# A change to a kernel

A Trainium2 kernel in raw Bass. Each change is traced through the code before it is run; then its result is given, and at the end why.

## The inputs

From the reference program:

~~~python
D_MODEL = 1024
BATCH = 1
SEQ = 512
DEPTH = 1
CTX_LEN = 256
GRID_W = 64
RET_HEADS = 8
RET_DK = 64
RET_DV = 64
QK_WIDTH = RET_HEADS * RET_DK
RET_WIDTH = RET_HEADS * RET_DV
RET_CHUNK = 128
ROPE_PAIRS_PER_AXIS = RET_DK // 4
ROPE_BASE = 10000.0
FNET_GROUPS = 4
FNET_GROUP_DIM = 128
FNET_WIDTH = FNET_GROUPS * FNET_GROUP_DIM
MIX_WIDTH = RET_WIDTH + FNET_WIDTH
Q_OFF = 0
K_OFF = Q_OFF + QK_WIDTH
V_OFF = K_OFF + QK_WIDTH
G_OFF = V_OFF + RET_WIDTH
F_OFF = G_OFF + RET_WIDTH
IN_WIDTH = F_OFF + FNET_WIDTH
PEER_HEADS = 8
PEER_D_KEY = 256
PEER_N_KEYS = 128
PEER_N_EXPERTS = PEER_N_KEYS * PEER_N_KEYS
PEER_TOPK = 16
PEER_BLOCK = 128
N_MOD = 6
EPS = 1e-6
kernel_name = 'hybrid_retention_fnet_peer_dit_layer'
_drawn_inputs = setup_inputs
def setup_inputs(seed: int = 0) -> dict:
    key = jax.random.key(seed)
    ks = jax.random.split(key, 24)
    f32 = jnp.float32
    def nrm(k, shape, scale):
        return jax.random.normal(k, shape, f32) * scale
    def gain(k, shape):
        return 1.0 + 0.05 * jax.random.normal(k, shape, f32)
    base_decay = -(5.0 + jnp.arange(RET_HEADS, dtype=f32)) * np.float32(np.log(2.0))
    return {
        'x': nrm(ks[0], (BATCH, SEQ, D_MODEL), 1.0),
        'c': nrm(ks[1], (BATCH, D_MODEL), 1.0),
        'ctx': nrm(ks[2], (BATCH, CTX_LEN, D_MODEL), 1.0),
        'c_ctx': nrm(ks[3], (D_MODEL,), 1.0),
        'w_ada': nrm(ks[4], (DEPTH, D_MODEL, N_MOD * D_MODEL), 0.5 * D_MODEL ** -0.5),
        'b_ada': nrm(ks[5], (DEPTH, N_MOD * D_MODEL), 0.01),
        'norm_pre_mix': gain(ks[6], (DEPTH, D_MODEL)),
        'norm_post_mix': gain(ks[7], (DEPTH, D_MODEL)),
        'w_in': nrm(ks[8], (DEPTH, D_MODEL, IN_WIDTH), D_MODEL ** -0.5),
        'ret_decay_fwd': base_decay[None, :] + nrm(ks[9], (DEPTH, RET_HEADS), 0.05),
        'ret_decay_bwd': base_decay[None, :] + nrm(ks[10], (DEPTH, RET_HEADS), 0.05),
        'ret_norm_gain': gain(ks[11], (DEPTH, RET_WIDTH)),
        'w_out': nrm(ks[12], (DEPTH, MIX_WIDTH, D_MODEL), MIX_WIDTH ** -0.5),
        'norm_pre_ffn': gain(ks[13], (DEPTH, D_MODEL)),
        'norm_post_ffn': gain(ks[14], (DEPTH, D_MODEL)),
        'peer_w_query': nrm(ks[15], (DEPTH, D_MODEL, PEER_HEADS * PEER_D_KEY), D_MODEL ** -0.5),
        'peer_sub_keys_1': nrm(ks[16], (DEPTH, PEER_N_KEYS, PEER_D_KEY // 2), (PEER_D_KEY // 2) ** -0.5),
        'peer_sub_keys_2': nrm(ks[17], (DEPTH, PEER_N_KEYS, PEER_D_KEY // 2), (PEER_D_KEY // 2) ** -0.5),
        'peer_u': nrm(ks[18], (DEPTH, PEER_N_EXPERTS, D_MODEL), D_MODEL ** -0.5),
        'peer_v': nrm(ks[19], (DEPTH, PEER_N_EXPERTS, D_MODEL), D_MODEL ** -0.5),
    }
def setup_inputs(seed=0):
    import zlib
    import numpy as np
    out = dict(_drawn_inputs(seed))
    spreads = {}
    factors = {'norm_post_ffn': 3.984}
    for name, (base, spread) in spreads.items():
        noise = np.random.default_rng([zlib.crc32(name.encode()), seed]).standard_normal(out[name].shape)
        drawn = base * np.exp(spread * noise) if base else spread * noise
        out[name] = jnp.asarray(drawn.astype(out[name].dtype))
    for name, factor in factors.items():
        out[name] = (out[name] * factor).astype(out[name].dtype)
    return out
~~~

## The kernel

This version passes the check below. Parts that the changes do not touch are left out, as marked.

~~~python
from contextlib import ExitStack
import numpy as np
import concourse.bass as bass
from concourse import mybir
F32 = mybir.dt.float32
F32R = mybir.dt.float32r
U32 = mybir.dt.uint32
F16 = mybir.dt.float16
ALU = mybir.AluOpType
ACT = mybir.ActivationFunctionType
AX = mybir.AxisListType.X
P = 128
D = 1024
KC = D // P
N = 512
TB = N // P
NCTX = 256
CB = NCTX // P
GRID_W = 64
HEADS = 8
DH = 64
PAIRS = HEADS // 2
# ... lines 23 to 55 left out
def build(nc, x, ctxt, cols, w_ada, w_in, w_out, w_q, keys, u_t, v_nat, rope, dft, dft_small, ident_in,
# ... lines 57 to 60 left out
    with es:
# ... lines 62 to 64 left out
        K = 1024
# ... lines 66 to 90 left out
        dec_rows = at("dec_rows", rA + 12 * K, [PAIRS, 2, P])
        ck_w = at("ck_w", rA + 16 * K, [2, CB, W512])
        state = [at("state_fwd", rA + 24 * K, [TB, PAIRS, P]), at("state_bwd", rF, [TB, PAIRS, P])]
# ... lines 94 to 96 left out
        ada_w = [at(f"ada_w{k}", rE + 8 * K * k if k < 4 else rF + 8 * K * (k - 4), [2 * D]) for k in range(KC)]
        mod_rows = at("mod_rows", rI, [2 * D])
# ... lines 99 to 112 left out
        scores = at("scores", rE, [HEADS, N])
# ... lines 114 to 117 left out
        cx = at("cx", rJ + 8 * K, [CB, D])
# ... lines 119 to 129 left out
        cv_sb = at("cv_sb", rG + 8 * K, [CB, W512])
        ck_sb = at("ck_sb", rG + 12 * K, [CB, W512])
        cT_hi = at("cT_hi", rB, [KC, NCTX], F32R)
        cT_lo = at("cT_lo", rB + 8 * K, [KC, NCTX], F32R)
        qT = at("qT", rB, [PAIRS, N])
        kT = at("kT", rB + 8 * K, [PAIRS, N])
        f_hi = at("f_hi", rI, [TB, W512], F32R)
        f_lo = at("f_lo", rI + 8 * K, [TB, W512], F32R)
        ret_hi = at("ret_hi", rI, [PAIRS, N], F32R)
        ret_lo = at("ret_lo", rI + 8 * K, [PAIRS, N], F32R)
        ret_sq = at("ret_sq", rI + 12 * K, [2, N])
        ret_rs = at("ret_rs", rA + 16 * K, [PAIRS, N])
        mix_r = at("mix_r", rF, [PAIRS, N])
# ... lines 143 to 153 left out
        ident = small("ident", [P])
        rope_sb = small("rope_sb", [TB, ROPE_KINDS, 32])
        csil = small("csil", [KC, 2])
# ... lines 157 to 171 left out
        ck_pos = small("ck_pos", [2, CB])
        ck_dec = small("ck_dec", [2, CB, HEADS])
# ... lines 174 to 177 left out
        chunk_dec = small("chunk_dec", [2, PAIRS])
# ... lines 179 to 182 left out
        mask = at("mask", tv_at, [HEADS, P])
# ... lines 184 to 195 left out
        ps = es.enter_context(nc.psum_tensor("ps", [P, 8, 512], F32))
# ... lines 197 to 199 left out
        ada_in = [sem(f"ada_in{k}") for k in range(KC)]
        part_in = [sem(f"part_in{i}") for i in range(PART_RING)]
        raw_in = [sem(f"raw_in{i}") for i in range(RAW)]
        ada_used, split_hi, split_lo, split_used = (
            sem("ada_used"), sem("split_hi"), sem("split_lo"), sem("split_used"))
        iotas, silu_done, lg_step = sem("iotas"), sem("silu_done"), sem("lg_step")
        ada_done, rows_out, modc_done, part_done = sem("ada_done"), sem("rows_out"), sem("modc_done"), sem("part_done")
# ... lines 207 to 216 left out
        dft1_done, y_r, y_l, dft2_done, four_r, four_l = (
            sem("dft1_done"), sem("y_r"), sem("y_l"), sem("dft2_done"), sem("four_r"), sem("four_l"))
        ret_step, ret_act, st_done, st_taken = sem("ret_step"), sem("ret_act"), sem("st_done"), sem("st_taken")
        kw_done, st_scaled, exp_step = sem("kw_done"), sem("st_scaled"), sem("exp_step")
        ckd_done, ckw_done = sem("ckd_done"), sem("ckw_done")
# ... lines 222 to 224 left out
        rsq_done, rsum_done, rms_done, rrt_done, rinv_done, normed, mixr_done, ret_r, ret_l = (
            sem("rsq_done"), sem("rsum_done"), sem("rms_done"), sem("rrt_done"), sem("rinv_done"), sem("normed"),
# ... lines 227 to 274 left out
        def _(sp):
# ... lines 276 to 287 left out
            for kc in range(KC):
                sp.dma_start(ada_w[kc][:], w_ada[kc * P:(kc + 1) * P, 0:2 * D]).then_inc(ada_in[kc], 16)
# ... lines 290 to 378 left out
        def _(pool):
# ... lines 380 to 383 left out
            pool.iota(ck_pos[:, 0, :], [[-P, CB]], base=NCTX - 1, channel_multiplier=-1,
                      allow_small_or_imprecise_dtypes=True).then_inc(iotas, 1)
            pool.iota(ck_pos[:, 1, :], [[P, CB]], base=0, channel_multiplier=1,
# ... lines 387 to 403 left out
            pool.wait_ge(dft1_done, 8)
# ... lines 405 to 421 left out
        def _(act):
# ... lines 423 to 425 left out
            act.dma_start(ident[:], ident_in).then_inc(ident_ld, 16)
# ... lines 427 to 430 left out
            act.activation(csil[:].rearrange("p c t -> p (c t)"), colp[:, C_C:C_BADA], ACT.Silu).then_inc(silu_done, 1)
# ... lines 432 to 443 left out
            squares([(cx[:, tb, :], TB + tb) for tb in range(CB)], None, TB)
            act.wait_ge(ms_done, 1)
            act.activation(rs[:, 0:6], ss[:, 0:6], ACT.Sqrt).then_inc(rt_done, 1)
# ... lines 447 to 452 left out
            act.wait_ge(ada_done, 1)
            act.activation(mod_rows[0:2, 0:D], ps[0:2, 0:2, :].rearrange("p a n -> p (a n)"),
                           ACT.Copy).then_inc(rows_out, 1)
            def round_unit(n):
                s = n
                raw_ready(act, n)
                if s < SPLIT:
                    act.wait_ge(ada_used, s + 1)
                if 20 <= s < 20 + SPLIT:
                    act.wait_ge(*((ret_done, 2), (ret_done, 4), (st_done, 2), (st_done, 2))[s - 20])
                if s >= SPLIT:
                    act.wait_ge(*unit_used(s - SPLIT))
                act.activation(ws_hi[s % SPLIT][:], raw[:, n % RAW, :], ACT.Copy).then_inc(split_hi, 1)
            def take_piece(p):
# ... lines 467 to 472 left out
                for cb in range(CB if p < 2 else 0):
                    src = ps[:, c_banks[p][cb], :]
                    act.activation([ck_sb, cv_sb][p][:, cb, :], src, ACT.Copy,
                                   scale=[DH ** -0.5, 1.0][p]).then_inc(proj_taken, 1)
            for p in range(n_proj):
                for j in range(4):
                    round_unit(4 * p + j)
# ... lines 480 to 502 left out
            round_dft(2)
            round_dft(3)
            act.wait_ge(tail_in, 32)
            act.activation(dfs_hi[:], dfs_raw[:], ACT.Copy).then_inc(dft_r, 1)
            take_piece(n_proj - 1)
            act.wait_ge(ckd_done, 4)
            act.activation(ck_dec[:], ck_dec[:], ACT.Exp).then_inc(ret_act, 1)
            act.activation(chunk_dec[:].rearrange("p d c -> p (d c)"), lg[:, 0:2 * PAIRS], ACT.Exp,
                           scale=float(P)).then_inc(ret_act, 1)
            act.wait_ge(expo_done, HEADS)
            act.activation(mask[:], mask[:], ACT.Exp).then_inc(mask_done, 1)
            def round_y(g):
                for t in range(2):
                    act.wait_ge(dft1_done, 2 * g + t + 1)
                    if g >= 2:
                        act.wait_ge(dft2_done, g - 1)
                    act.activation(y_hi[:, g % 2, t, :], ps[:, 2 * g + t, :], ACT.Copy).then_inc(y_r, 1)
            def round_four(g):
                act.wait_ge(dft2_done, g + 1)
                act.activation(four_hi[:, g, :], ps[:, 2 * g, :], ACT.Copy).then_inc(four_r, 1)
            round_y(0)
            round_y(1)
            round_four(0)
            round_y(2)
            round_four(1)
            round_y(3)
            round_four(2)
            round_four(3)
            if upto < 3:
                return
            def square(c2):
                act.wait_ge(ret_done, c2 + 1)
                if c2 >= 2:
                    act.wait_ge(rsum_done, c2 - 1)
                act.activation(ret_sq[:, c2 % 2, :], ps[:, 2 * c2 + 1, :], ACT.Square).then_inc(rsq_done, 1)
            act.wait_ge(dft1_done, 8)
            act.wait_ge(iotas, 7)
            for c2 in range(PAIRS):
# ... lines 541 to 555 stand in the diff
            round_unit(22)
            round_ret(0)
            round_ret(1)
            round_unit(23)
            round_ret(2)
            round_ret(3)
            if upto < 4:
                return
            for m in range(4):
                round_unit(24 + m)
            act.wait_ge(mixr_done, PAIRS)
            for r in range(2):
                for a in range(2):
                    act.wait_ge(gg_sum, 2 * r + a + 1)
                    act.activation(gg[:, r, a * 512:a * 512 + 512], ps[:, 4 * r + 2 * a + 1, :],
                                   ACT.Copy).then_inc(gg_step, 1)
            def square_y(tb):
                act.wait_ge(y_whole, tb + 1)
                if tb:
                    act.wait_ge(ysq_done, tb)
                act.activation(junk2[:, 0, :], y_banks[:, tb, :], ACT.Square,
                               accum_out=ss[:, tb:tb + 1]).then_inc(ysq_done, 1)
            def root_y(tb):
                act.wait_ge(yms_done, tb + 1)
                act.activation(rs[:, tb:tb + 1], ss[:, tb:tb + 1], ACT.Sqrt).then_inc(yrt_done, 1)
            def square_x(tb):
                act.wait_ge(x2_done[1 - tb // 2], tb % 2 + 1)
                if tb:
                    act.wait_ge(xsq_done, tb)
                act.activation(junk2[:, 1, :], x2[:, tb, :], ACT.Square, accum_out=ss[:, 4 + tb:5 + tb]).then_inc(xsq_done, 1)
            def root_x(tb):
                act.wait_ge(xms_done, tb + 1)
                act.activation(rs[:, 4 + tb:5 + tb], ss[:, 4 + tb:5 + tb], ACT.Sqrt).then_inc(xrt_done, 1)
            for m in range(3):
                round_unit(28 + m)
            for tb in range(TB):
                square_y(tb)
                root_y(tb)
# ... lines 594 to 603 left out
            for m in range(2 * PH):
                if m >= 3:
                    round_unit(28 + m)
# ... lines 607 to 673 left out
            def root(tb):
                act.wait_ge(fms_done, tb + 1)
                act.activation(rs[:, tb:tb + 1], ss[:, tb:tb + 1], ACT.Sqrt).then_inc(frt_done, 1)
# ... lines 677 to 684 left out
        def _(dve):
# ... lines 686 to 696 left out
            lgs(dve.reciprocal(lgt[:, 5, :], lgt[:, 3, :]))
# ... lines 698 to 705 left out
            dve.reciprocal(rs[:, 0:6], rs[:, 0:6]).then_inc(rs_done, 1)
# ... lines 707 to 709 left out
            for tb in range(CB):
                dve.tensor_scalar(cx[:, tb, :], cx[:, tb, :], rs[:, TB + tb:TB + tb + 1], None, ALU.mult).then_inc(xn_done, 1)
            msteps = [0]
            def modulation(bank, bada, gain):
                sh = ps[:, bank, 0:2 * KC].rearrange("p (c t) -> p c t", t=2)
                sc = ps[:, bank, 2 * KC:4 * KC].rearrange("p (c t) -> p c t", t=2)
                dve.tensor_tensor(mod_b[:], sh, colp[:, bada:bada + KC].unsqueeze(2).broadcast_to([P, KC, 2]),
                                  ALU.add).then_inc(mod_step, 1)
                dve.tensor_tensor(mod_t[:], sc, colp[:, bada + KC:bada + 2 * KC].unsqueeze(2).broadcast_to([P, KC, 2]),
# ... lines 719 to 721 left out
                dve.scalar_tensor_tensor(mod_a[:], mod_t[:], 1.0,
                                         colp[:, gain:gain + KC].unsqueeze(2).broadcast_to([P, KC, 2]),
# ... lines 724 to 729 left out
            dve.wait_ge(ada_done, 1)
            dve.tensor_copy(mod_rows[0:2, D:2 * D], ps[0:2, 2:4, :].rearrange("p a n -> p (a n)")).then_inc(rows_out, 1)
# ... lines 732 to 736 left out
            def rest_unit(n):
                dve.wait_ge(split_hi, n + 1)
                dve.tensor_tensor(ws_lo[n % SPLIT][:], raw[:, n % RAW, :], ws_hi[n % SPLIT][:].bitcast(F32),
                                  ALU.subtract).then_inc(split_lo, 1)
# ... lines 741 to 750 left out
            def add_parts(i):
                for u in part_group(i):
                    g, kc = divmod(u, KC)
                    dve.wait_ge(part_in[u % PART_RING], 16 * (u // PART_RING + 1))
                    if kc == 0:
                        dve.tensor_scalar(part_acc[g][:], part_w[u % PART_RING][:], csil[:, kc, 0:1], None,
                                          ALU.mult).then_inc(part_done, 1)
                    else:
                        dve.wait_ge(part_done, u)
                        dve.scalar_tensor_tensor(part_acc[g][:], part_w[u % PART_RING][:], csil[:, kc, 0:1],
                                                 part_acc[g][:], ALU.mult, ALU.add).then_inc(part_done, 1)
            for j in range(4):
                if j == 0:
                    rest_unit(0)
# ... lines 765 to 768 left out
                if j < 3:
                    rest_unit(j + 1)
# ... lines 771 to 773 left out
            def rope_all(t, kind):
                for tb in range(TB):
                    s = tb % 2
                    src = t[:, tb, :].rearrange("p (h a r) -> p h a r", h=HEADS, a=2)
                    one = rope_tmp[:, s, 0, :].rearrange("p (h a r) -> p h a r", h=HEADS, a=2)
                    two = rope_tmp[:, s, 1, :].rearrange("p (h a r) -> p h a r", h=HEADS, a=2)
                    def table(k):
                        return rope_sb[:, tb, kind + k, :].unsqueeze(1).broadcast_to([P, HEADS, 32])
# ... lines 782 to 792 left out
            for p in range(n_proj + 1):
                for j in range(4 if 0 < p < n_proj else 0):
                    rest_unit(4 * p + j)
# ... lines 796 to 817 left out
                if p == 4:
                    dve.wait_ge(proj_taken, 20)
                    rope_all(q_sb, 0)
            if upto < 2:
                return
            for m in range(4):
                dve.wait_ge(dft_r, m + 1)
                dve.tensor_tensor(dft_lo[:, 2 * m:2 * m + 2, :], dft_raw[:, 2 * m:2 * m + 2, :],
                                  dft_hi[:, 2 * m:2 * m + 2, :].bitcast(F32), ALU.subtract).then_inc(dft_l, 1)
            dve.wait_ge(dft_r, 5)
            dve.tensor_tensor(dfs_lo[:], dfs_raw[:], dfs_hi[:].bitcast(F32), ALU.subtract).then_inc(dft_l, 1)
            def rest_y(g):
                for t in range(2):
                    dve.wait_ge(y_r, 2 * g + t + 1)
                    dve.tensor_tensor(y_lo[:, g % 2, t, :], ps[:, 2 * g + t, :], y_hi[:, g % 2, t, :].bitcast(F32),
                                      ALU.subtract).then_inc(y_l, 1)
            def rest_four(g):
                dve.wait_ge(four_r, g + 1)
                dve.tensor_tensor(four_lo[:, g, :], ps[:, 2 * g, :], four_hi[:, g, :].bitcast(F32),
                                  ALU.subtract).then_inc(four_l, 1)
            dve.wait_ge(iotas, 7)
            for d in range(2):
                for jb in range(CB):
                    dve.tensor_scalar(ck_dec[:, d, jb, :], lg[:, 8 + 8 * d:16 + 8 * d], ck_pos[:, d, jb:jb + 1], None,
                                      ALU.mult).then_inc(ckd_done, 1)
            dve.tensor_scalar(r_fwd[:], delta[:], 0.0, None, ALU.max).then_inc(ret_step, 1)
            dve.tensor_scalar(r_bwd[:], delta[:], -1.0, 0.0, ALU.mult, ALU.max).then_inc(ret_step, 1)
            dve.wait_ge(ret_step, 2)
            for h in range(HEADS):
                dve.tensor_scalar(mask[:, h, :], r_bwd[:], lg[:, 16 + h:17 + h], None, ALU.mult).then_inc(exp_step, 1)
            for h in range(HEADS):
                dve.wait_ge(exp_step, h + 1)
                dve.scalar_tensor_tensor(mask[:, h, :], r_fwd[:], lg[:, 8 + h:9 + h], mask[:, h, :], ALU.mult,
                                         ALU.add).then_inc(expo_done, 1)
            def by_heads(t):
                return t.rearrange("p (h e) -> p h e", h=HEADS)
            def weighted_key(d, n):
                c = n if d == 0 else TB - 1 - n
# ... lines 856 to 861 stand in the diff
            weighted_key(0, 0)
            rest_y(1)
            weighted_key(0, 1)
            rest_four(0)
            weighted_key(0, 2)
            rest_y(2)
            weighted_key(1, 0)
            rest_four(1)
# ... lines 870 to 887 stand in the diff
                dve.tensor_tensor(scores[:, h, :].rearrange("p (c n) -> p c n", c=TB),
                                  ps[:, 2 * (h % 3), :].rearrange("p (c n) -> p c n", c=TB),
                                  mask[:, h, :].unsqueeze(1).broadcast_to([P, TB, P]), ALU.mult).then_inc(msc_done, 1)
            def blocks_of(t, a):
                return t[64 * a:64 * a + 64].rearrange("p (c m) -> p c m", c=PAIRS)[:, :, 64 * a:64 * a + 64]
            def scan(d):
                dve.wait_ge(st_done, d + 1)
                dve.wait_ge(iotas, 13)
                dve.wait_ge(ret_act, 2)
                for n in range(TB):
                    new = state[d][:, n, :, :].rearrange("p c m -> p (c m)")
                    if n:
                        dve.wait_ge(st_taken, 2 * (TB * d + n))
                        dve.tensor_tensor(state[d][:, n, :, :], state[d][:, n - 1, :, :],
                                          chunk_dec[:, d, :].unsqueeze(2).broadcast_to([P, PAIRS, P]),
                                          ALU.mult).then_inc(st_scaled, 1)
                        dve.wait_ge(st_scaled, (TB - 1) * d + n)
                    for a in range(2):
                        own = blocks_of(ps[:, 1 + 2 * n, :], a)
                        if n:
                            ins = dve.tensor_tensor(blocks_of(new, a), blocks_of(new, a), own, ALU.add)
                        else:
                            ins = dve.tensor_copy(blocks_of(new, a), own)
                        ins.then_inc(st_taken, 1)
            def mean_square(c2):
                dve.wait_ge(rsum_done, c2 + 1)
                dve.tensor_scalar(ret_rs[:, c2, :], ps[:, 6, :], 1.0 / DH, EPS, ALU.mult, ALU.add).then_inc(rms_done, 1)
            def decayed(c2):
                for d in range(2):
                    dve.wait_ge(dec_done, 2 * c2 + d + 1)
                    if c2 >= 2:
                        dve.wait_ge(ret_done, c2 - 1)
                    dve.tensor_tensor(q_dec[:, c2 % 2, d, :].rearrange("p (c n) -> p c n", c=TB),
# ... lines 921 to 930 stand in the diff
            scan(1)
            masked(5)
            decayed(1)
# ... lines 934 to 950 stand in the diff
                for c2 in pairs:
                    dve.wait_ge(normed, c2 + 1)
                    dve.scalar_tensor_tensor(mix_r[:, c2, :], mix_r[:, c2, :], colp[:, C_RET + c2:C_RET + c2 + 1],
                                             gate[:, c2, :], ALU.mult, ALU.mult).then_inc(mixr_done, 1)
            def norm_rest(pairs):
                for c2 in pairs:
# ... lines 957 to 968 stand in the diff
                                  ident[:].unsqueeze(1).broadcast_to([P, KC, P]),
                                  mod2[:, g, :].unsqueeze(2).broadcast_to([P, KC, P]), ALU.mult).then_inc(diag_done, 1)
            if upto < 4:
                return
            for m in range(4, 8):
                rest_unit(20 + m)
            def mean_y(tb):
                dve.wait_ge(ysq_done, tb + 1)
                dve.tensor_scalar(ss[:, tb:tb + 1], ss[:, tb:tb + 1], 1.0 / D, EPS, ALU.mult, ALU.add).then_inc(yms_done, 1)
            def mean_x(tb):
                dve.wait_ge(xsq_done, tb + 1)
                dve.tensor_scalar(ss[:, 4 + tb:5 + tb], ss[:, 4 + tb:5 + tb], 1.0 / D, EPS, ALU.mult,
                                  ALU.add).then_inc(xms_done, 1)
                dve.wait_ge(xrt_done, tb + 1)
                dve.reciprocal(rs[:, 4 + tb:5 + tb], rs[:, 4 + tb:5 + tb]).then_inc(xrs_done, 1)
            for m in range(3):
                rest_unit(28 + m)
            dve.wait_ge(x_again, 16)
            dve.wait_ge(gg_step, 4)
            mean_y(0)
            for tb in range(TB):
                if tb + 1 < TB - 1:
                    mean_y(tb + 1)
                dve.wait_ge(yrt_done, tb + 1)
                dve.reciprocal(rs[:, tb:tb + 1], rs[:, tb:tb + 1]).then_inc(yrs_done, 1)
                dve.wait_ge(yrs_done, tb + 1)
                dve.scalar_tensor_tensor(out_tmp[:, tb, :], y_banks[:, tb, :], rs[:, tb:tb + 1], gg[:, 0, :], ALU.mult,
                                         ALU.mult).then_inc(y_scaled, 1)
                if tb >= 2:
                    dve.wait_ge(y_scaled, tb + 1)
                    dve.tensor_tensor(x2[:, tb, :], x2[:, tb, :], out_tmp[:, tb, :], ALU.add).then_inc(x2_done[0], 1)
                if tb == TB - 2:
                    mean_y(TB - 1)
            for tb in range(TB):
                mean_x(tb)
                dve.wait_ge(xrs_done, tb + 1)
                dve.tensor_scalar(xn2[:, tb, :], x2[:, tb, :], rs[:, 4 + tb:5 + tb], None, ALU.mult).then_inc(xn_done, 1)
# ... lines 1006 to 1018 left out
            for m in range(2 * PH):
                if m >= 3:
                    rest_unit(28 + m)
# ... lines 1022 to 1029 left out
            with dve.Fori(0, TB) as tb:
# ... lines 1031 to 1052 left out
                step(dve.tensor_tensor(cand[:], tv[:, 0, :, :].unsqueeze(3).broadcast_to([P, PH, TOPK, TOPK]),
                                       tv[:, 1, :, :].unsqueeze(2).broadcast_to([P, PH, TOPK, TOPK]), ALU.add))
# ... lines 1055 to 1062 left out
                for half in range(2):
                    step(dve.tensor_tensor(eq[:].rearrange("p h k a -> p (h k) a"),
                                           cpf[:, half, :].unsqueeze(2).broadcast_to([P, PICKS, TOPK]),
                                           iota_k[:].unsqueeze(1).broadcast_to([P, PICKS, TOPK]), ALU.is_equal))
                    step(dve.tensor_tensor(eq[:], eq[:], tif[:, half, :, :].unsqueeze(2).broadcast_to([P, PH, TOPK, TOPK]),
# ... lines 1068 to 1070 left out
                step(dve.tensor_tensor(picks[:, 2, bass.ds(tb, 1), :].rearrange("p a (h k) -> p (a h) k", h=PH), best,
                                       sm[:, 0:PH].unsqueeze(2).broadcast_to([P, PH, TOPK]), ALU.subtract))
# ... lines 1073 to 1077 left out
            dve.reciprocal(sm[:], sm[:]).then_inc(soft_step, 1)
            dve.wait_ge(soft_step, 2)
            pw = picks[:, 2, :, :].rearrange("p b (h k) -> p (b h) k", h=PH)
            dve.tensor_tensor(pw, pw, sm[:].unsqueeze(2).broadcast_to([P, TB * PH, TOPK]), ALU.mult).then_inc(soft_step, 1)
# ... lines 1082 to 1112 left out
                if k == 0:
                    dve.wait_ge(grp_in[buf], group_use)
                if not first:
                    dve.wait_ge(coef_l, b + (-1))
                dve.tensor_tensor(coef[:, p, :].rearrange("p (a t) -> p a t", t=CHUNK),
                                  grp_g[:, buf, k, :].rearrange("p (a t) -> p a t", t=CHUNK),
                                  grp_w[:, buf, :, k, :], ALU.mult).then_inc(coef_done, 1)
            def rests(b, p):
                dve.wait_ge(v_hi, b + 1)
                dve.tensor_tensor(ws_lo[p][:], blk_raw[:, p, :], ws_hi[p][:].bitcast(F32), ALU.subtract).then_inc(v_lo, 1)
                dve.wait_ge(coef_r, b + 1)
                dve.tensor_tensor(coef_lo[:, p, :], coef[:, p, :], coef_hi[:, p, :].bitcast(F32),
                                  ALU.subtract).then_inc(coef_l, 1)
            def groups(o, first):
                for buf in range(BUFS):
                    for k in range(GRP):
                        n = buf * GRP + k
                        b = GRP * BUFS * o + n
                        coefficients(b, 32 * GRP * o + 32 * GRP, buf, k, first and n < 2)
                        rests(b, k % 2)
            dve.wait_ge(w_mm, PART_B)
            groups(0, True)
            with dve.Fori(1, EB // (GRP * BUFS)) as o:
                groups(o, False)
            for tb in range(TB):
                dve.wait_ge(fsq_done, tb + 1)
                dve.tensor_scalar(ss[:, tb:tb + 1], ss[:, tb:tb + 1], 1.0 / D, EPS, ALU.mult, ALU.add).then_inc(fms_done, 1)
                dve.wait_ge(frt_done, tb + 1)
                dve.reciprocal(rs[:, tb:tb + 1], rs[:, tb:tb + 1]).then_inc(frs_done, 1)
                dve.wait_ge(frs_done, tb + 1)
                dve.scalar_tensor_tensor(fin[:, tb, :], ps[:, 2 * tb:2 * tb + 2, :].rearrange("p a n -> p (a n)"),
                                         rs[:, tb:tb + 1], gg[:, 1, :], ALU.mult, ALU.mult).then_inc(f_scaled, 1)
                if tb % 2:
                    dve.wait_ge(f_scaled, tb + 1)
                    dve.tensor_tensor(fin[:, tb, :], fin[:, tb, :], x2[:, tb, :], ALU.add).then_inc(fin_done[0], 1)
        @block.tensor
        def _(pe):
            def split_mm(o, lh, ll, rh, rl, start, stop):
# ... lines 1151 to 1162 stand in the diff
                        pe.wait_ge(ct_taken if m % 2 else xt_taken, kc - 1)
                    for tb in range(CB if m % 2 else TB):
                        src = (cx if m % 2 else xs)[:, tb, kc * P:(kc + 1) * P]
                        last = pe.transpose(ps[:, 4 + m % 4, tb * P:(tb + 1) * P], src, ident[:])
                    last.then_inc(tr_done, 1)
            pe.wait_ge(silu_done, 1)
            for kc in range(4):
                ada_chunk(kc)
            pe.wait_ge(ident_ld, 16)
            pe.wait_ge(xn_done, 6)
            for kc in range(4):
                transposed(kc)
            ada_chunk(4)
# ... lines 1176 to 1191 stand in the diff
                lo = ws_lo[s % SPLIT][:].rearrange("p (c n) -> p c n", c=2)
                return hi, lo
            if upto < 1:
                return
            def transpose_pair(m):
                if m >= 4:
                    pe.wait_ge(qk_taken, m - 3)
                for tb in range(TB):
                    src = (k_sb if m < 4 else q_sb)[:, tb, (m % 4) * P:(m % 4 + 1) * P]
                    last = pe.transpose(ps[:, m % 4, tb * P:(tb + 1) * P], src, ident[:])
                last.then_inc(qk_tr, 1)
            def sum_parts():
                pe.wait_ge(part_done, parts)
                pe.wait_ge(iotas, 8)
                pe.wait_ge(proj_taken, 16)
                pe.wait_ge(f_rest, TB)
                for g in range(4):
                    for c in range(KC):
                        last = pe.matmul(ps[:, 4, g * KC + c:g * KC + c + 1], part_acc[g][:, c * P:(c + 1) * P],
                                         ones[:, 0:1], start=True, stop=True)
                last.then_inc(mod2_sum, 1)
            for p in range(n_proj):
                for j in range(4):
                    s = 4 * p + j
                    pe.wait_ge(split_lo, s + 1)
                    if p == 0:
                        pe.wait_ge(full_lo, 4 * j + 4)
                    if p == 3 and j == 3:
                        sum_parts()
                    if p == 4 and j == 2:
                        pe.wait_ge(rope_step, 5 * TB)
                        pe.wait_ge(proj_taken, 20)
                        for m in range(4):
                            transpose_pair(m)
                    hi, lo = unit_k(s)
                    rows_of = [(hT_hi, hT_lo, tb, x_banks[p][tb]) for tb in range(TB)]
                    rows_of += [(cT_hi, cT_lo, cb, c_banks[p][cb]) for cb in range(len(c_banks[p]))]
                    for r, (th, tl, tb, bank) in enumerate(rows_of):
# ... lines 1230 to 1248 left out
            def dft1(g):
                for t in range(2):
# ... lines 1251 to 1260 left out
                    last.then_inc(dft1_done, 1)
# ... lines 1262 to 1278 left out
            def states(d):
                pe.wait_ge(ckw_done, 4)
                pe.wait_ge(kw_done, (TB - 1) * (d + 1))
                if d:
                    pe.wait_ge(st_taken, 2 * TB)
                for c2 in range(PAIRS):
                    col = slice(c2 * P, (c2 + 1) * P)
                    for jb in range(CB):
                        pe.matmul(ps[:, 1, col], ck_w[:, d, jb, col], cv_sb[:, jb, col], start=jb == 0,
                                  stop=jb == CB - 1)
                for n in range(TB - 1):
                    for c2 in range(PAIRS):
                        col = slice(c2 * P, (c2 + 1) * P)
                        last = pe.matmul(ps[:, 3 + 2 * n, col], k_w[:, d, n, col],
                                         v_sb[:, n if d == 0 else TB - 1 - n, col], start=True, stop=True)
                last.then_inc(st_done, 1)
            def score(h):
                r = slice(64 * (h % 2), 64 * (h % 2) + 64)
                if h >= 3:
                    pe.wait_ge(msc_done, h - 2)
                for c in range(TB):
                    tok = slice(c * P, (c + 1) * P)
                    last = pe.matmul(ps[:, 2 * (h % 3), tok], kT[r, h // 2, tok], qT[r, h // 2, tok], start=True,
                                     stop=True)
                last.then_inc(sc_done, 1)
            def outputs(c2):
                bank = ps[:, 2 * c2 + 1, :]
                pe.wait_ge(qd_done, 2 * c2 + 2)
                pe.wait_ge(st_taken, 4 * TB)
                for d in range(2):
                    for c in range(TB):
                        tok = slice(c * P, (c + 1) * P)
                        pe.matmul(bank[:, tok], state[d][:, c if d == 0 else TB - 1 - c, c2, :],
                                  q_dec[:, c2 % 2, d, tok], start=d == 0 and c == 0, stop=False,
                                  skip_group_check=True)
                pe.wait_ge(msc_done, 2 * c2 + 2)
                for h in (2 * c2, 2 * c2 + 1):
                    a = h % 2
                    for c in range(TB):
                        tok = slice(c * P, (c + 1) * P)
                        last = pe.matmul(ps[64 * a:64 * a + 64, 2 * c2 + 1, tok], v_sb[:, c, h * DH:(h + 1) * DH],
                                         scores[:, h, tok], start=False, stop=True, skip_group_check=True)
                last.then_inc(ret_done, 1)
            def sum_squares(c2):
                pe.wait_ge(rsq_done, c2 + 1)
                if c2:
                    pe.wait_ge(rms_done, c2)
# ... lines 1326 to 1334 stand in the diff
            score(5)
# ... lines 1336 to 1347 stand in the diff
                if half == 1:
                    pe.wait_ge(diag_done, 2)
                    for r in range(2):
                        for a in range(2):
                            pe.matmul(ps[:, 4 * r + 2 * a + 1, :], ones[:], diag[:, r, a * 512:a * 512 + 512],
                                      start=True, stop=True).then_inc(gg_sum, 1)
                for n, j in enumerate(OUT_ORDER):
                    s = 20 + 4 * half + n
                    pe.wait_ge(split_lo, s + 1)
                    if half == 0 and n == 0:
                        pe.wait_ge(rms_done, PAIRS)
                    if half == 0 and j < 2:
                        pe.wait_ge(ret_l, 2 * j + 2)
                    if half == 1 and n == 0:
                        pe.wait_ge(gg_step, 4)
                    hi, lo = unit_k(s)
                    for tb in range(TB):
                        for kk in range(2):
                            kc = 2 * j + kk
                            mh, ml = (ret_hi, ret_lo) if kc < 4 else (four_hi, four_lo)
                            last = split_mm(ps[:, 2 * tb + half, :], mh[:, kc % 4, tb * P:(tb + 1) * P],
                                            ml[:, kc % 4, tb * P:(tb + 1) * P], hi[:, kk, :], lo[:, kk, :],
                                            n == 0 and kk == 0, n == 3 and kk == 1)
                        if half == 1 and n == 3:
                            last.then_inc(y_whole, 1)
                    if half == 0 or n < 3:
                        last.then_inc(split_used, 1)
            pe.wait_ge(xn_done, 10)
            for m in range(KC):
                if m >= 6:
                    pe.wait_ge(full_done, 2 * KC + m - 5)
                for tb in range(TB):
                    last = pe.transpose(ps[:, 1 + m % 6, tb * P:(tb + 1) * P], xn2[:, tb, m * P:(m + 1) * P], ident[:])
                last.then_inc(tr_done, 1)
            def key_scores(m):
                pe.wait_ge(q_taken, m + 1)
                if m >= 2:
                    pe.wait_ge(s_taken, m - 1)
# ... lines 1386 to 1437 left out
            for r in range(3):
                for tb in range(TB):
                    last = pe.transpose(ps[:, 2 + r, tb * P:(tb + 1) * P], picks[:, r, tb, :], ident[:])
# ... lines 1441 to 1486 left out
def tables():
# ... lines 1488 to 1490 left out
    pairs = DH // 4
    freqs = (np.float32(10000.0) ** (-np.arange(pairs, dtype=np.float32) / np.float32(pairs))).astype(np.float32)
    ang = np.concatenate([row_ids[:, None] * freqs, col_ids[:, None] * freqs], axis=-1).astype(np.float32)
    cos, sin = np.cos(ang).astype(np.float32), np.sin(ang).astype(np.float32)
    s = np.float32(DH ** -0.5)
# ... lines 1496 to 1504 left out
    return rope, np.ascontiguousarray(big.astype(f)), np.ascontiguousarray(small.astype(f)), np.eye(P, dtype=f)
def layout(x, c, ctx, c_ctx, w_ada, b_ada, norm_pre_mix, norm_post_mix, w_in, ret_decay_fwd, ret_decay_bwd,
# ... lines 1507 to 1512 left out
    dec_pairs = np.repeat(dec.reshape(2, PAIRS, 2).transpose(2, 0, 1).reshape(2, 2 * PAIRS), DH, axis=0)
    dec_heads = np.broadcast_to(dec.reshape(1, 2 * HEADS), (P, 2 * HEADS))
    cols = np.concatenate([cc, col(b_ada[0], 6 * KC), col(norm_pre_mix[0], KC), col(norm_pre_ffn[0], KC),
                           col(norm_post_mix[0], KC), col(norm_post_ffn[0], KC), col(ret_norm_gain[0], PAIRS), dec_pairs,
# ... lines 1517 to 1519 left out
    rope, dft, dft_small, ident = tables()
    return {"x": np.asarray(x)[0], "ctxt": np.asarray(ctx)[0], "cols": cols, "w_ada": np.asarray(w_ada)[0],
            "w_in": np.asarray(w_in)[0], "w_out": np.asarray(w_out)[0],
            "w_q": np.asarray(peer_w_query)[0], "keys": keys, "u_t": u_t, "v_nat": np.asarray(peer_v)[0],
            "rope": rope, "dft": dft, "dft_small": dft_small, "ident_in": ident}
# ... lines 1525 to 1539 left out
~~~

## The check

Each version is built for the chip and then run in the instruction-level simulator with its race detector on. The run must end, and the outputs must be finite and agree with the reference within bounds. A version can fail by a data race, a semaphore race, a deadlock, NaN or inf, wrong values, a read of memory that it has not written, or a refusal by the build. The simulator fills memory that was never written with NaN and refuses most reads of bytes that still belong to an earlier tile.

## Change 1, to the kernel above

~~~diff
--- before.py
+++ after.py
@@ -541,15 +541,19 @@
                 for d in range(2):
                     act.activation(dec_rows[:, c2, d, :], pos_rows[:, d, :], ACT.Exp,
                                    scale=lg[:, d * PAIRS + c2:d * PAIRS + c2 + 1]).then_inc(dec_done, 1)
+            def root_ret(c2):
+                act.wait_ge(rms_done, c2 + 1)
+                act.activation(ret_rs[:, c2, :], ret_rs[:, c2, :], ACT.Sqrt).then_inc(rrt_done, 1)
             square(0)
+            root_ret(0)
             square(1)
+            round_unit(20)
+            root_ret(1)
             square(2)
-            round_unit(20)
+            root_ret(2)
             square(3)
             round_unit(21)
-            for c2 in range(PAIRS):
-                act.wait_ge(rms_done, c2 + 1)
-                act.activation(ret_rs[:, c2, :], ret_rs[:, c2, :], ACT.Sqrt).then_inc(rrt_done, 1)
+            root_ret(3)
             def round_ret(c2):
                 act.wait_ge(mixr_done, c2 + 1)
                 act.activation(ret_hi[:, c2, :], mix_r[:, c2, :], ACT.Copy).then_inc(ret_r, 1)
@@ -856,6 +860,11 @@
                 dve.tensor_tensor(by_heads(k_w[:, d, n, :]), by_heads(k_sb[:, c, :]),
                                   ck_dec[:, d, 1 - d, :].unsqueeze(2).broadcast_to([P, HEADS, DH]),
                                   ALU.mult).then_inc(kw_done, 1)
+            def weighted_context(d):
+                for jb in range(CB):
+                    dve.tensor_tensor(by_heads(ck_w[:, d, jb, :]), by_heads(ck_sb[:, jb, :]),
+                                      ck_dec[:, d, jb, :].unsqueeze(2).broadcast_to([P, HEADS, DH]),
+                                      ALU.mult).then_inc(ckw_done, 1)
             dve.wait_ge(split_used, 4 * n_proj)
             dve.wait_ge(ret_act, 1)
             rest_y(0)
@@ -870,18 +879,13 @@
             weighted_key(1, 1)
             rest_y(3)
             weighted_key(1, 2)
+            dve.wait_ge(dft1_done, 8)
+            weighted_context(0)
             rest_four(2)
+            weighted_context(1)
             rest_four(3)
             if upto < 3:
                 return
-            dve.wait_ge(dft1_done, 8)
-            dve.wait_ge(ret_act, 1)
-            for d in range(2):
-                for jb in range(CB):
-                    dve.tensor_tensor(ck_w[:, d, jb, :].rearrange("p (h e) -> p h e", h=HEADS),
-                                      ck_sb[:, jb, :].rearrange("p (h e) -> p h e", h=HEADS),
-                                      ck_dec[:, d, jb, :].unsqueeze(2).broadcast_to([P, HEADS, DH]),
-                                      ALU.mult).then_inc(ckw_done, 1)
             def masked(h):
                 dve.wait_ge(mask_done, 1)
                 dve.wait_ge(sc_done, h + 1)
@@ -921,10 +925,10 @@
                                       qT[:, c2, :].rearrange("p (c n) -> p c n", c=TB),
                                       dec_rows[:, c2, d, :].unsqueeze(1).broadcast_to([P, TB, P]),
                                       ALU.mult).then_inc(qd_done, 1)
+            scan(0)
             masked(0)
             masked(1)
             masked(2)
-            scan(0)
             masked(3)
             masked(4)
             decayed(0)
@@ -934,17 +938,7 @@
             masked(6)
             masked(7)
             decayed(2)
-            decayed(3)
-            mean_square(0)
-            mean_square(1)
-            mean_square(2)
-            rest_unit(20)
-            mean_square(3)
-            rest_unit(21)
             def norm(pairs):
-                for c2 in pairs:
-                    dve.wait_ge(rrt_done, c2 + 1)
-                    dve.reciprocal(ret_rs[:, c2, :], ret_rs[:, c2, :]).then_inc(rinv_done, 1)
                 for c2 in pairs:
                     dve.wait_ge(rinv_done, c2 + 1)
                     dve.tensor_tensor(mix_r[:, c2, :], ps[:, 2 * c2 + 1, :], ret_rs[:, c2, :], ALU.mult).then_inc(normed, 1)
@@ -957,12 +951,26 @@
                     dve.wait_ge(ret_r, c2 + 1)
                     dve.tensor_tensor(ret_lo[:, c2, :], mix_r[:, c2, :], ret_hi[:, c2, :].bitcast(F32),
                                       ALU.subtract).then_inc(ret_l, 1)
+            def inverse(c2):
+                dve.wait_ge(rrt_done, c2 + 1)
+                dve.reciprocal(ret_rs[:, c2, :], ret_rs[:, c2, :]).then_inc(rinv_done, 1)
+            mean_square(0)
+            decayed(3)
+            inverse(0)
+            rest_unit(20)
+            mean_square(1)
+            inverse(1)
+            mean_square(2)
+            mean_square(3)
+            rest_unit(21)
             norm((0, 1))
+            inverse(2)
+            norm_rest((0, 1))
             rest_unit(22)
-            norm_rest((0, 1))
+            inverse(3)
             norm((2, 3))
+            norm_rest((2, 3))
             rest_unit(23)
-            norm_rest((2, 3))
             dve.wait_ge(mod2_step, 4)
             for r, g in enumerate((0, 3)):
                 dve.tensor_tensor(diag[:, r, :].rearrange("p (c n) -> p c n", c=KC),
@@ -1151,12 +1159,12 @@
                 pe.matmul(o, lh, rh, start=start, stop=False, skip_group_check=True)
                 pe.matmul(o, lh, rl, start=False, stop=False, skip_group_check=True)
                 return pe.matmul(o, ll, rh, start=False, stop=stop, skip_group_check=True)
-            def ada_chunk(kc):
+            def ada_chunk(kc, signal=ada_used):
                 pe.wait_ge(ada_in[kc], 16)
                 for n in range(4):
                     last = pe.matmul(ps[0:2, n, :], csil[:, kc, :], ada_w[kc][:, n * 512:(n + 1) * 512],
-                                     start=kc == 0, stop=kc == KC - 1)
-                last.then_inc(ada_used, 1)
+                                     start=kc == 0, stop=kc == KC - 2)
+                last.then_inc(signal, 1)
             def transposed(kc):
                 for m in (2 * kc, 2 * kc + 1):
                     if m >= 4:
@@ -1176,16 +1184,16 @@
             ada_chunk(5)
             for kc in range(4, KC):
                 transposed(kc)
-            ada_chunk(6)
-            pe.wait_ge(ada_in[KC - 1], 16)
-            for n in range(4):
-                last = pe.matmul(ps[0:2, n, :], csil[:, KC - 1, :], ada_w[KC - 1][:, n * 512:(n + 1) * 512],
-                                 start=False, stop=True)
-            last.then_inc(ada_done, 1)
+            ada_chunk(6, ada_done)
             pe.wait_ge(rows_out, 2)
             pe.wait_ge(xt_taken, KC - 1)
             for ch in range(2 * KC):
-                last = pe.transpose(ps[:, 4, 2 * ch:2 * ch + 2], mod_rows[0:2, ch * P:(ch + 1) * P], ident[0:2, 0:2])
+                pe.matmul(ps[:, 4, 2 * ch:2 * ch + 2], mod_rows[0:2, ch * P:(ch + 1) * P], ident[0:2, 0:2],
+                          start=ch == 0, stop=False, skip_group_check=True)
+            pe.wait_ge(ada_in[KC - 1], 16)
+            for ch in range(2 * KC):
+                last = pe.matmul(ps[:, 4, 2 * ch:2 * ch + 2], ada_w[KC - 1][:, ch * P:(ch + 1) * P],
+                                 csil[:, KC - 1, :], start=False, stop=True, skip_group_check=True)
             last.then_inc(modc_done, 1)
             def unit_k(s):
                 hi = ws_hi[s % SPLIT][:].rearrange("p (c n) -> p c n", c=2)
@@ -1326,9 +1334,9 @@
                 pe.matmul(ps[:, 6, :], blocks[:], ret_sq[:, c2 % 2, :], start=True, stop=True).then_inc(rsum_done, 1)
             pe.wait_ge(iotas, 11)
             pe.wait_ge(four_l, 4)
+            states(0)
             for h in range(3):
                 score(h)
-            states(0)
             score(3)
             score(4)
             states(1)
@@ -1336,12 +1344,13 @@
             outputs(0)
             score(6)
             score(7)
+            sum_squares(0)
             outputs(1)
             outputs(2)
-            sum_squares(0)
+            sum_squares(1)
             outputs(3)
-            for c2 in range(1, PAIRS):
-                sum_squares(c2)
+            sum_squares(2)
+            sum_squares(3)
             if upto < 4:
                 return
             for half in range(2):
~~~

### Trace

1. The hunks, in diff order.
 - ACT: `root_ret(c2)` replaces a trailing loop and is interleaved with `square`. `round_unit(20)` moves ahead of `square(2)`. It touches `ret_rs`, `rms_done`, `rrt_done`.
 - DVE: `weighted_context(d)` is defined. Its calls, with the `dft1_done` 8 wait, move before `rest_four(2)` and `rest_four(3)`. It touches `ck_w`, `ckw_done`.
 - DVE: `scan(0)` moves before `masked(0)`.
 - DVE: `mean_square`, `decayed(3)`, the reciprocals (`inverse`), `norm`, `norm_rest` and `rest_unit(20..23)` are reordered.
 - PE: `ada_chunk` gains `signal`, and its stop is at kc 6. The chunk 7 product goes directly into bank 4, after 16 identity matmuls that replace the transposes.
 - PE: `states(0)` moves ahead of the scores, and `sum_squares` interleaves with `outputs`.

2. Ada counts. Chunks 0 to 5 now raise `ada_used` to 6, where it was 7; chunk 6 raises `ada_done` to 1. Does a printed wait need 7? `round_unit` waits `ada_used` s+1 for s < SPLIT. Its index `[s - 20]` into four entries bounds SPLIT at 4, so at most 4 is asked. Both `wait_ge(ada_done, 1)` are met. Other waiters may sit in omitted lines; nothing printed asks for 7.

3. Ada values. Banks 0 to 3 hold the sum of chunks 0 to 6: start at kc 0, stop at kc 6 (`KC - 2`). ACT and DVE copy that partial sum to `mod_rows`, and PE waits `rows_out` 2. For each ch, lhsT `mod_rows[0:2, ...]` is [2,128] and rhs `ident[0:2,0:2]` is [2,2], giving [128,2], the transpose. Then `ada_w[7]` [128,128] as lhsT with `csil[:,7,:]` [128,2] also gives [128,2], for the same 128 output columns. The sum is the full product; ch 0..15 covers 2048 columns and 32 PSUM columns. All operands are SBUF, and the output is fp32 PSUM.

4. Written bits in bank 4. Could later `start=False` matmuls add to old transposes? The Trainium skill's PSUM page says a `first_mm` matmul clears the bits of the whole 2 KiB bank over the quadrants it writes. M is 128, so ch 0 clears all four quadrants. Then ch 1..15 overwrite their disjoint columns and set the bits. The second loop uses `start=False` and adds. Only one start occurs, so no partial sum is discarded.

5. Bank 4 ownership. Its last earlier user is m = 12 (kc 6, x). `pe.wait_ge(xt_taken, KC - 1)` asks for 7, the count of that evacuation. Readers of banks 0 to 3 are on other banks. `modc_done` comes from the last matmul of the second loop, so it also covers the `mod_rows` reads before `f_hi` reuses rI.

6. `ada_w[7]`, at rF+24K, is now read after `ada_done`. `ada_in[7]` 16 orders its load. The printed rF users, `state_bwd` and `mix_r`, occupy the first 8 KiB and come far later. Whether other tensors share rF+24K depends on omitted lines.

7. `weighted_context`. `ck_dec` needs Exp: `dve.wait_ge(ret_act, 1)` still stands before `rest_y(0)`. `by_heads` is defined above it, with the same shapes. `ck_w` is rA+16K to 24K. The removed position also followed `rest_four(3)`, hence all of dft2; now only `dft1_done` 8 precedes. Does dft2 read those bytes? The addresses of `y_hi` and `y_lo` are left out. The kept wait on dft1 names dft1's operands as the tenant. `ckw_done` still reaches 4, before `four_l` 4.

8. `states(0)` first. PE waits `four_l` 4, which follows every read of the y and four banks; the states use banks 1, 3, 5, 7 and the scores 0, 2, 4. `ckw_done` 4 and `kw_done` 3 precede `rest_four(3)` on DVE. `scan(0)` waits `st_done` 1, `iotas` 13 and `ret_act` 2, none of which needs a mask. The printed Pool wait before that tail is `dft1_done` 8, already reached. `states(1)` waits `st_taken` 8, supplied by `scan(0)`. `score(3)` waits `msc_done` 1, and `masked(0)` follows `scan(0)`. The order cannot lock.

9. Trip c2 = 0. PE does `outputs(0)`, scores 6 and 7, then `sum_squares(0)` on `rsq_done` 1. ACT's `square(0)` needs `ret_done` 1, then `root_ret(0)` blocks on `rms_done` 1. DVE reaches `mean_square(0)` after `masked(7)`, which needs `sc_done` 8, before `sum_squares(0)` in PE order, and after `decayed(2)`, which needs `ret_done` 1. All are available, so `rms_done` becomes 1.

10. Middle trips. `outputs(1)` needs `qd_done` 4, `outputs(2)` 6; both are ready. `decayed(3)` needs `ret_done` 2. `inverse(0)` needs `rrt_done` 1. `rest_unit(20)` needs `split_hi` 21 from `round_unit(20)`, which waits `ret_done` 2. PE `sum_squares(1)` needs `rsq_done` 2, given by `square(1)` before that unit, and `rms_done` 1. `mean_square(1)` raises `rms_done` to 2, so `root_ret(1)` and `inverse(1)` go.

11. Last trips. `outputs(3)` needs `qd_done` 8, from `decayed(3)`. `square(2)` needs `ret_done` 3 and `rsum_done` 1; `sum_squares(2)` needs `rms_done` 2. `mean_square(2)` frees `root_ret(2)`, then `square(3)` (`ret_done` 4, `rsum_done` 2), `sum_squares(3)`, `mean_square(3)`. `rest_unit(21)` follows `round_unit(21)`. No cycle appears through `rms_done` 4.

12. `mix_r` shares rF with `state_bwd`, which `outputs(3)` still reads. Can `norm((0, 1))` write too soon? `mean_square(3)` precedes it and waits `rsum_done` 4, raised after `outputs(3)`; the skill's TensorE page states that matmuls complete in program order. Ordered.

13. `ret_rs` shares rA+16K with `ck_w`. `mean_square(0)` follows `rsum_done` 1, after `states(1)`. Could `q_dec` live there, now that `outputs(1)` and `outputs(2)` run later? `decayed(0)` is written before `states(1)` must end, but the address of `q_dec` is left out.

14. `ret_sq` slots: `square(2)` reuses slot 0 after `rsum_done` 1, `square(3)` slot 1 after 2. `ret_lo` pairs 2 and 3 overlay `ret_sq`, and `norm_rest((2, 3))` follows `rsum_done` 4. Bank 6: each `sum_squares` waits `rms_done` c2. Odd banks: DVE's `norm` follows all squares through `rsum_done` 4, so ACT and DVE never read one together.

15. Tail. `norm_rest((0, 1))` needs `ret_r` 2, after ACT's `round_unit(22)`, which needs `st_done` 2 and old unit releases, not `rest_unit(22)`. `norm_rest((2, 3))` needs `round_unit(23)` and then `round_ret(2)`; `rest_unit(22)` is already issued. `inverse(2)` and `inverse(3)` each precede `norm((2, 3))`, which waits `rinv_done` 3 and 4.

16. Weighing. No printed line yields a fault. The riskiest new access is `mix_r` over `state_bwd` beside the earlier `sum_squares`, closed by `mean_square(3)`'s `rsum_done` 4. The accumulated bank 4 is closed by the single `start=ch == 0`. Remaining doubt rests on hidden tenants of rA+16K and rF+24K and hidden `ada_used` waits. The forecast is that it passes.

Verdict before the run: it passes the check (chance of passing: 82 in 100).

### Result

The version passed the check.

## Why change 1 passed

A near version deadlocked:

~~~text
DeadlockException: Deadlock detected!
simulate(): machine quiescent with 20 timeline(s) still parked — deadlock:
  core 0 I-1234: parked on SemWait { wait: SyncWait { sync_type: semaphore, id: 198, ant_name: Some("y_scaled"), wait_mode: sem_ge_imm, wait_value: Some(1), wait_reg: None }, receive_overhead_ns: 35 }
  core 0 I-1500: parked on SemWait { wait: SyncWait { sync_type: semaphore, id: 183, ant_name: Some("rms_done"), wait_mode: sem_ge_imm, wait_value: Some(2), wait_reg: None }, receive_overhead_ns: 8 }
[cut]
~~~

From that version to this one:

~~~diff
--- before.py
+++ after.py
@@ -548,6 +548,6 @@
             root_ret(0)
             square(1)
+            round_unit(20)
             root_ret(1)
-            round_unit(20)
             square(2)
             root_ret(2)
~~~

The narrow place is the exchange between ACT and DVE around unit 20. DVE issues `inverse(0)`, `rest_unit(20)`, `mean_square(1)` in that order. `rest_unit(20)` waits `split_hi` 21, which ACT's `round_unit(20)` supplies, and only the later `mean_square(1)` raises `rms_done` to 2.

In the passing version ACT issues `round_unit(20)` before `root_ret(1)`. The unit waits `ret_done` 2, not `rms_done` 2, so `split_hi` reaches 21, DVE goes on to `mean_square(1)`, and `root_ret(1)` is then released.

The near version had those two ACT lines the other way round. ACT stood at `act.wait_ge(rms_done, c2 + 1)` with c2 = 1, DVE stood at `dve.wait_ge(split_hi, n + 1)` with n = 20, and each waited for an instruction queued behind the other's wait. The message's I-1500, parked on `rms_done` 2, fits this. The message names no engine, but among the printed waits it can only be `root_ret(1)`: the other wait for that value, in `sum_squares(2)` on PE, stands behind a wait for `rsq_done` 3, which `square(2)` raises only after `root_ret(1)` in ACT's queue. The `y_scaled` wait, I-1234, is for a later DVE stage that was not reached.

The rule comes from the code's waits, with ACT and DVE strict FIFO by the Trainium skill's TensorE page. The pass was in the simulator; a chip run is not run.

The trace in hindsight. The forecast was right. Steps 10 and 11 decided it: step 10 takes `split_hi` 21 from `round_unit(20)` on `ret_done` 2, then lets `mean_square(1)` free `root_ret(1)`, and step 11 follows the remaining trips. Step 16 names `mix_r` over `state_bwd` as the riskiest place, while the near run shows the order of these two ACT calls to be a place that did break. One sentence of step 7 is too strong: `dft1_done` 8 is not all that precedes `weighted_context(0)`, since `rest_four(1)` stands before it and waits `four_r` 2, which ACT raises after `dft2_done` 2; only the later dft2 groups are left unordered, and the forecast does not change. No other false step was found. Steps 2, 6, 7, 8, 13 and 15 lean on left-out lines: further `ada_used` waiters, tenants of rF+24K and of `ck_w`'s bytes, the Pool lines before `iotas` 13, the place of `q_dec`, and `unit_used`. The pass settles these doubts for the simulated run only.

To carry over. When per-pair steps on two in-order engines are interleaved, walk both queues together and check that each wait's producer does not stand behind a wait on the other engine that needs a later instruction of this one; here `round_unit(20)` had to precede `root_ret(1)` because `rest_unit(20)` precedes `mean_square(1)`.
